# A change to a kernel

A Trainium2 kernel in raw Bass. Each change is traced through the code before it is run; then its result is given, and at the end why.

## The inputs

From the reference program:

~~~python
D_MODEL = 1024
BATCH = 1
SEQ = 256
DEPTH = 2
N_A = DEPTH // 2
N_B = DEPTH - N_A
N_DENSE = (DEPTH + 1) // 2
N_MOE = DEPTH // 2
GLA_HEADS = 4
GLA_DK = D_MODEL // 2 // GLA_HEADS
GLA_DV = D_MODEL // GLA_HEADS
GLA_QK = GLA_HEADS * GLA_DK
GLA_V = GLA_HEADS * GLA_DV
GLA_GATE_RANK = 16
GLA_GATE_NORM = 16.0
GLA_CHUNK = 64
GLA_IN = 2 * GLA_QK + GLA_V + GLA_GATE_RANK + GLA_V
SB_HEADS = 8
SB_HEAD_DIM = D_MODEL // SB_HEADS
SB_BLOCK = 128
FFN_DIM = 2816
N_EXPERTS = 8
TOP_K = 2
EXPERT_DIM = 3584
RMS_EPS = 1e-6
DEPTH_2 = 1
HEAD_DIM = 64
A_HEADS = D_MODEL // 128
B_HEADS = D_MODEL // 256
C_HEADS = D_MODEL // 256
A_DIM = A_HEADS * HEAD_DIM
B_DIM = B_HEADS * HEAD_DIM
C_DIM = C_HEADS * HEAD_DIM
D_MIX = A_DIM + B_DIM + C_DIM
IN_SPLITS = (A_DIM, A_DIM, A_DIM, A_HEADS, 2 * B_DIM, B_DIM, B_HEADS, B_HEADS, B_DIM, C_DIM, C_DIM, C_DIM, C_DIM)
IN_WIDTH = 3 * A_DIM + A_HEADS + 4 * B_DIM + 2 * B_HEADS + 4 * C_DIM
Q_BLOCK = 128
MLSTM_CHUNK = 64
EPS = 1e-6
def setup_inputs(seed=0):
    out = dict(first_inputs(seed))
    for name, value in second_inputs(seed + 1).items():
        if name != "x":
            out[name + "_2"] = value
    return out
def setup_inputs(seed=0):
    import zlib
    import numpy as np
    out = dict(_drawn_inputs(seed))
    spreads = {}
    factors = {'norm_mix_g_2': 2.69,
     'a_q_g_2': 4.95,
     'a_k_g_2': 6.463,
     'out_g_2': 3.938,
     'norm_ffn_g_2': 4.613,
     'ffn_conv_b_2': 4.601}
    for name, (base, spread) in spreads.items():
        noise = np.random.default_rng([zlib.crc32(name.encode()), seed]).standard_normal(out[name].shape)
        drawn = base * np.exp(spread * noise) if base else spread * noise
        out[name] = __import__('jax').numpy.asarray(drawn.astype(out[name].dtype))
    for name, factor in factors.items():
        out[name] = (out[name] * factor).astype(out[name].dtype)
    return out
~~~

## The kernel

This version passes the check below. Parts that the changes do not touch are left out, as marked.

~~~python
def build(nc, IN, out):
    import concourse.bass as bass
    from concourse import mybir
    from contextlib import ExitStack
    F32, F32R, I32 = mybir.dt.float32, mybir.dt.float32r, mybir.dt.int32
    ACT, ALU, AX = mybir.ActivationFunctionType, mybir.AluOpType, mybir.AxisListType
    P = 128
    _, S, D = IN["x"].shape
    TT = S // P
    KD = D // P
    EPS = 1e-6
    NEG = -1e30
    F1 = IN["ffn_w_gate"].shape[2]
    F2 = IN["w_down_2"].shape[1]
    _, NE, _, FE = IN["moe_w_gate"].shape
# ... lines 16 to 25 left out
    EJ = 512
    NEJ = FE // EJ
# ... lines 28 to 41 left out
    with ctx:
        def sb(name, shape, dt=F32):
            return ctx.enter_context(nc.sbuf_tensor(name, shape, dt))
        sems = {}
        def sg(name):
            if name not in sems:
                sems[name] = ctx.enter_context(nc.semaphore(name))
            return sems[name]
# ... lines 50 to 84 left out
        bank = [ctx.enter_context(nc.psum_tensor(f"bank{b}", [P, 512], F32)) for b in range(8)]
        ar_at = [0]
        def ar_reset(at=0):
# ... lines 88 to 95 left out
        at = [0, 0, 0]
# ... lines 97 to 238 left out
        def see(eng, label):
            b, n = turns[label]
            eng.wait_ge(full[b], n + 1)
            return bank[b]
# ... lines 243 to 338 left out
        class Hi(Split):
            def one(self, i):
# ... lines 341 to 346 left out
                nc.scalar.activation(wh[:, i % NW, :], raw[:, i % NR, :], ACT.Copy).then_inc(hi_ready[ph], 1)
# ... lines 348 to 355 left out
        for j in range(NEJ):
# ... lines 357 to 359 left out
        uorder += [("d", NEJ - 1, 0), ("d", NEJ - 1, 1)]
        UC = len(uorder)
# ... lines 362 to 427 left out
        xg = ar(KD * P).rearrange("p (k s) -> p k s", k=KD)
        xgh, xgl = xTh[:, :, 0:P], xTl[:, :, 0:P]
# ... lines 430 to 480 left out
        def _(sp):
# ... lines 482 to 490 left out
            def load_expert(c, e):
                kind, j, k = uorder[c % UC]
                ee = e + c // UC
                to, arrived = moe_raw(c)
                if kind == "d":
# ... lines 496 to 498 left out
                else:
                    src = IN["moe_w_gate" if kind == "g" else "moe_w_up"][0, bass.ds(ee, 1), k * (D // 2):(k + 1) * (D // 2),
# ... lines 501 to 682 left out
        def _(act):
# ... lines 684 to 686 left out
            def split_x(blocks, src=xT, written=None, to=xTh):
                for i, (lab, ix) in enumerate(blocks):
# ... lines 689 to 692 left out
                    A(V.activation(to[ix], src[ix], ACT.Copy), "xh_ready")
# ... lines 694 to 719 left out
            def query(b):
                A(V.activation(g["Q"][:, b * 512:(b + 1) * 512], see(act, ("q", b))[:, :], ACT.Copy, scale=GDK ** -0.5),
                  frees=("q", b))
                hi.upto(pos["q", b] + NW)
            def key(b):
                A(V.activation(g["K"][:, b * 512:(b + 1) * 512], see(act, ("k", b))[:, :], ACT.Copy), frees=("k", b))
# ... lines 726 to 738 left out
            def value(c, t):
                A(V.activation(gv[:, t, c * 512:(c + 1) * 512], see(act, ("v", c, t))[:, :], ACT.Copy), frees=("v", c, t))
# ... lines 741 to 752 left out
            value(0, 0)
            value(0, 1)
            value(1, 0)
            for t in range(TT):
                squares(t, 0)
            value(1, 1)
# ... lines 759 to 769 left out
            def ffn(f, conv):
                for j in range(NJ1):
# ... lines 772 to 781 left out
                        last_tap(0, gp)
                        hi.upto(min(pos[f, j, "g"] + NW, len(pieces) - 1))
                        gone(act, (f, j, "g"))
                        A(V.activation(f_sg[:, j % 2, :], f_cu[:, j % 2, 0:512], ACT.Silu), "silu_" + f)
                        last_tap(1, see(act, (f, j, "u")))
                    else:
                        if j >= 2:
                            act.wait_ge(sg("act_" + f), j - 1)
                        A(V.activation(f_sg[:, j % 2, :], gp[:, :], ACT.Silu), frees=(f, j, "g"))
                    hi.upto(min(pos[f, j, "g"] + NW, len(pieces) - 1))
                    act.wait_ge(sg("act_" + f), j + 1)
                    A(V.activation(acth[:, j % 2, :], f_act[:, j % 2, :], ACT.Copy), "acth_" + f)
                hi.upto(min(pos[f, NJ1 - 1, "d"] + NW - 1, len(pieces) - 1))
            split_x(quarters("n1"))
            hi.upto(pos[("wo", 1), 1] + NW)
            ffn("f1", False)
            norm(lambda t: [("f1", "acc", t, 0), ("f1", "acc", t, 1)])
            split_x(quarters("n2"), written="kv_x")
            hi.upto(pos["sk", 1])
            def value(c, t):
                A(V.activation(sv[:, t, c * 512:(c + 1) * 512], see(act, ("sv", c, t))[:, :], ACT.Copy), frees=("sv", c, t))
            for t in range(TT):
                value(0, t)
            hi.upto(pos[("sv", 0), 1] + NW)
            for b in range(4):
                A(V.activation(skT[:, 2 * b:2 * b + 2, :].rearrange("p h s -> p (h s)"), see(act, ("sk", b))[:, :], ACT.Copy),
                  frees=("sk", b))
                hi.upto(pos["sk", b] + NW)
            for t in range(TT):
                value(1, t)
                split_x(quarters("n2")[2 * t:2 * t + 2], xq)
            hi.upto(pos["sq", 3])
            def decays(hp):
                h2 = slice(2 * hp, 2 * hp + 2)
                for hd in (2 * hp, 2 * hp + 1):
                    A(V.activation(sE[:, hd, :], see(act, ("z", hd))[:, 0:384], ACT.Abs))
                A(V.activation(sE[:, h2, :], sE[:, h2, :], ACT.Exp, scale=-1.0))
            def logs(hp):
                h2 = slice(2 * hp, 2 * hp + 2)
                A(V.activation(sE[:, h2, :], sE[:, h2, :], ACT.Ln, bias=c_one), "sb_ln")
            for b in range(4):
                A(V.activation(sqT[:, 2 * b:2 * b + 2, :].rearrange("p h s -> p (h s)"), see(act, ("sq", b))[:, :],
                               ACT.Copy, scale=float(P) ** -0.5), frees=("sq", b))
                if b < 3:
                    hi.upto(pos["sq", b] + NW)
                if b:
                    decays(b - 1)
                if b == 2:
                    for hp in range(2):
                        logs(hp)
            decays(3)
            for hp in range(2, 4):
                logs(hp)
            for hd in range(SH):
                A(V.activation(sU[:, hd, :], see(act, ("stay", hd))[:, 0:384], ACT.Exp), frees=("stay", hd))
            split_x(head_pairs)
            hi.upto(pos["sq", 3] + NW)
            def moe_hi(at, c):
                s = (M0 + c) % NW
                src, arrived = moe_raw(c)
                act.wait_ge(arrived, at(16 * (PC // NRX), 16 * (c // NRX + 1)))
                if c >= NW:
                    act.wait_ge(sg("moe_used"), at(PC, c - NW + 1))
                V.activation(wh[:, s, :], src, ACT.Copy).then_inc(sg("hi_moe"), 1)
            def at_first(a, b):
                return b
            for c in range(2):
                released(act, N_PRE - NW + c)
                moe_hi(at_first, c)
            norm(lambda t: [("swo", 0, t), ("swo", 1, t)])
            for c in range(2, NW):
                released(act, N_PRE - NW + c)
                moe_hi(at_first, c)
            act.wait_ge(sg("rt_max"), 1)
# ... lines 856 to 866 stand in the diff
                        n = NEJ * i + j
                        act.wait_ge(sg("moe_Tfull"), at(2 * NEJ, n + 1))
                        V.activation(eactTh[:, 4 * (n % 2):4 * (n % 2) + 4, :], bank[4][:, :].rearrange("p (k s) -> p k s", k=4),
                                     ACT.Copy).then_inc(sg("moe_actTh"), 1)
                    for q, (kind, j, k) in enumerate(uorder):
                        c = UC * i + q
                        if kind == "g" and k == 1:
                            n = NEJ * i + j
                            act.wait_ge(sg("moe_used"), at(PC, c + 1))
                            act.wait_ge(sg("moe_act"), at(2 * NEJ, n + 1))
                            V.activation(esg[:, n % 2, :], bank[n % 2][:, :], ACT.Silu).then_inc(sg("moe_silu"), 1)
                        tail = (kind, j, k) == ("d", NEJ - 2, 1)
                        if kind == "g" and k == 1 and j >= 1:
                            actT_hi(j - 1)
                        if (kind, j, k) == ("d", NEJ - 2, 0):
                            actT_hi(NEJ - 1)
                        if kind == "d" and j == NEJ - 1:
                            if k == 0:
                                act.wait_ge(sg("moe_yfull"), at(2, i + 1))
                            else:
                                act.wait_ge(sg("moe_used"), at(PC, UC * (i + 1)))
# ... lines 888 to 893 stand in the diff
                            hi.upto(N_PRE + c + NW - PC)
                        if (kind, j, k) == ("g", 4, 1):
# ... lines 896 to 902 stand in the diff
                A(V.activation(junk, h[:, t, :], ACT.Square, accum_out=ssq[:, 2 * t:2 * t + 1]), "ssq_ready")
                act.wait_ge(sg("hg"), t + 1)
                A(V.activation(junk, xn[:, t, :], ACT.Square, accum_out=ssq[:, 2 * t + 1:2 * t + 2]), "ssq_ready")
            split_x(quarters("n4"))
            for c0, n, to in ((C_AV, AD, b_av), (C_BV, BD, b_bv), (C_BO, BD, b_bo), (C_CI, BD, b_ci), (C_CG, BD, b_cg)):
                act.dma_start(to, IN["b_in_2"][0:1, c0:c0 + n].to_broadcast([P, n])).then_inc(sg("tmb_in"), 16)
            hi.upto(pos["ak", 0])
            act.wait_ge(sg("c_pre"), 1)
            A(V.activation(m["Q"], m["Q"], ACT.Silu))
            A(V.activation(m["K"], m["E"], ACT.Sigmoid, scale=-1.0), "c_sig")
            A(V.activation(m["qt"], m["W"], ACT.Exp, scale=-1.0))
            A(V.activation(lbp, lbp, ACT.Exp), "c_lb")
            A(V.activation(m["qt"], m["qt"], ACT.Ln, bias=c_one), "c_ln")
            hi.upto(pos["ak", 1])
            act.wait_ge(sg("c_ls"), 1)
            A(V.activation(m["W"], m["W"], ACT.Exp), "c_exp")
            act.wait_ge(sg("c_mixd"), 1)
            A(V.activation(m["W"], m["W"], ACT.Ln), "c_ln2")
            act.wait_ge(sg("hl_A"), 1)
            def ahead(i):
                for nm in hl_pieces.get(i - 1, []):
                    if nm in pos:
                        hi.upto(pos[nm] + NW)
                if i == 4:
                    act.wait_ge(sg("row_abs"), 1)
                    A(V.activation(cS[0:72, :], cS[0:72, :], ACT.Exp, scale=-1.0))
                    A(V.activation(mS[0:72, :], mS[0:72, :], ACT.Exp, scale=-1.0))
            exps("hl", m, ahead)
            hi.upto(pos[("av",), 1] + NW)
            act.wait_ge(sg("aqk"), 1)
            A(V.activation(rs[:, 0:4 * S], aq.rearrange("p b s -> p (b s)"), ACT.Square))
            A(V.activation(rs[:, 4 * S:8 * S], ak.rearrange("p b s -> p (b s)"), ACT.Square), "qk_sq")
            A(V.activation(cS[0:72, :], cS[0:72, :], ACT.Ln, bias=c_one[0:72, :]))
            A(V.activation(mS[0:72, :], mS[0:72, :], ACT.Ln, bias=c_one[0:72, :]), "row_ln")
            for i in range(4):
                A(V.activation(rs[:, i * 512:(i + 1) * 512], see(act, ("qkss", i))[:, :], ACT.Ln, scale=1.0 / HD, bias=c_eps),
                  frees=("qkss", i))
            for i in range(2):
                A(V.activation(rs[:, i * 4 * S:(i + 1) * 4 * S], rs[:, i * 4 * S:(i + 1) * 4 * S], ACT.Exp, scale=-0.5), "qk_rstd")
            A(V.activation(cg[:, :, :], cg[:, :, :], ACT.Silu))
            for t in range(TT):
                gone(act, ("bvo", t))
            A(V.activation(bog[:, :, :], bog[:, :, :], ACT.Sigmoid), "gates")
            def probs(hd):
                act.wait_ge(sg("s_max"), hd + 1)
                for t in range(TT):
                    sl = sS[:, hd % 3, 0:P] if t == 0 else sS[:, hd % 3, P:3 * P]
                    k = hd * TT + t
                    A(V.activation(sl, sl, ACT.Exp, bias=nmx[:, k:k + 1], accum_out=asum[:, k:k + 1]), "s_exp")
            probs(0)
            for hd in range(AH):
                if hd + 1 < AH:
                    probs(hd + 1)
                if hd == 2:
                    hi.upto(pos[("w2", 1), 1])
                A(V.activation(pTs[:, hd % 2, :], see(act, ("pT", hd))[:, 0:384], ACT.Copy), frees=("pT", hd))
            act.wait_ge(sg("b_pre"), 12)
            A(V.activation(bc[:, :, :], bc[:, :, :], ACT.Silu), "b_act")
            act.wait_ge(sg("o_fox"), 1)
            A(V.activation(osq[:, 0:TT * AD].rearrange("p (t n) -> p t n", t=TT), o_all[:, :, 0:AD], ACT.Square))
            A(V.activation(osq[:, TT * AD:TT * (AD + BD)].rearrange("p (t n) -> p t n", t=TT), o_all[:, :, AD + BD:D], ACT.Square),
              "o_sq")
            mt = see(act, "mT")[:, :].rearrange("p (a t r) -> p a t r", a=2, t=TT)
            A(V.activation(em.rearrange("p (t h) -> p t h", t=TT), mt[:, 0, :, 0:BH], ACT.Exp, scale=-1.0))
            A(V.activation(iT.rearrange("p (t h) -> p t h", t=TT), mt[:, 1, :, 0:BH], ACT.Copy), frees="mT")
            for hd in range(BH):
                gone(act, ("P2", hd))
                for st in range(TT):
                    sl = Dm[:, hd % 2, 0:S] if st == 0 else Dm[:, hd % 2, S:384]
                    A(V.activation(sl, sl, ACT.Exp, bias=iT[:, st * BH + hd:st * BH + hd + 1]), "d_exp")
            split_x(quarters("yy", True)[0:2])
            act.wait_ge(sg("o_lstm"), 1)
            A(V.activation(osq[:, TT * (AD + BD):TT * D].rearrange("p (t n) -> p t n", t=TT), o_all[:, :, AD:AD + BD], ACT.Square),
              "o_sq")
# ... lines 977 to 983 left out
        def _(dve):
# ... lines 985 to 1258 left out
            C(V.tensor_tensor(cmp1, cmp1, cmp2, ALU.add))
            C(V.tensor_reduce(rank, cmp1, AX.X, ALU.add))
            C(V.tensor_scalar(selx, rank, 1.5, None, ALU.is_lt), "rt_sel")
            C(V.tensor_reduce(mx, lg, AX.X, ALU.max))
            C(V.tensor_tensor(ex, lg, bcast(mx, [P, TT, NE]), ALU.subtract), "rt_max")
            pp = see(dve, "pos")[:, 0:TT * NE].rearrange("p (t e) -> p t e", t=TT)
            C(V.scalar_tensor_tensor(lg, pp, 1.0, selx, ALU.add, ALU.mult), frees="pos")
            for k in range(2):
                C(V.tensor_scalar(pm[:, k * NE:(k + 1) * NE, :], lg.rearrange("p t e -> p e t"), -1.0 - P * k, None, ALU.add))
            iota2 = iota[:, :].unsqueeze(1).to_broadcast([P, TT, P])
            def onehot(u, value):
                pmu = pm[:, bass.ds(u, 1), :].rearrange("p a t -> p (a t)")
                V.tensor_tensor(oh, iota2, pmu.unsqueeze(2).to_broadcast([P, TT, P]), ALU.is_equal).then_inc(sg("moe_oh"), 1)
                dve.wait_ge(sg("moe_oh"), value)
            def gates_now(u):
                V.tensor_copy(gnow, gt[:, bass.ds(u, 1), :].rearrange("p a t -> p (a t)")).then_inc(sg("moe_gates"), 1)
            def gather_out(half, b, value):
                dve.wait_ge(sg("moe_xgfull"), value)
                V.tensor_tensor(xg[:, 4 * half:4 * half + 4, :], b[:, :].rearrange("p (k s) -> p k s", k=4),
                                cols("ffn_norm", KD + 4 * half, 4).unsqueeze(2).to_broadcast([P, 4, P]),
                                ALU.mult).then_inc(sg("moe_xg"), 1)
            def xg_lo(half, value):
                hs = slice(4 * half, 4 * half + 4)
                dve.wait_ge(sg("moe_xh"), value)
                V.tensor_tensor(xgl[:, hs, :], xg[:, hs, :], xgh[:, hs, :].bitcast(F32), ALU.subtract).then_inc(sg("moe_xl"), 1)
            onehot(0, 1)
            C(V.tensor_reduce(cmax[0:1, 0:1], see(dve, "cnt")[0:1, 0:NE], AX.X, ALU.max), frees="cnt")
            C(V.tensor_scalar(cmax[0:1, 1:2], cmax[0:1, 0:1], 60.5, float(NPAIR), ALU.is_gt, ALU.mult))
            C(V.tensor_copy(more_i[0:1, 0:1], cmax[0:1, 1:2]), "more_ready")
            tick("moe_act")
            tick("moe_act")
            tick("moe_h")
            for half in range(2):
                gather_out(half, bank[7 if half == 0 else 0], half + 1)
            for half in range(2):
                xg_lo(half, half + 1)
            dve.wait_ge(sg("rt_exp"), 1)
            C(V.tensor_tensor(ex, ex, selx, ALU.mult))
            C(V.tensor_reduce(exs, ex, AX.X, ALU.add))
            C(V.reciprocal(exs, exs))
            for k in range(2):
                C(V.tensor_tensor(gt[:, k * NE:(k + 1) * NE, :], ex.rearrange("p t e -> p e t"),
                                  exs.unsqueeze(1).to_broadcast([P, NE, TT]), ALU.mult))
            gates_now(0)
            for c in range(2, NW):
                moe_lo_one(at_first, c)
            def experts(at, more_follow):
                for i in range(2):
                    def actT_lo(j):
                        n = NEJ * i + j
                        ks = slice(4 * (n % 2), 4 * (n % 2) + 4)
                        dve.wait_ge(sg("moe_actTh"), at(2 * NEJ, n + 1))
                        V.tensor_tensor(eactTl[:, ks, :], bank[4][:, :].rearrange("p (k s) -> p k s", k=4),
                                        eactTh[:, ks, :].bitcast(F32), ALU.subtract).then_inc(sg("moe_actTl"), 1)
                    def weights_lo(q):
                        if UC * i + q + NW < PC or more_follow:
                            moe_lo_one(at, UC * i + q + NW)
                    for q, (kind, j, k) in enumerate(uorder[:-2]):
                        if kind == "g" and k == 1 and j >= 1:
                            actT_lo(j - 1)
                        if (kind, j, k) == ("d", NEJ - 2, 0):
                            actT_lo(NEJ - 1)
                        if kind == "u" and k == 1:
                            n = NEJ * i + j
                            dve.wait_ge(sg("moe_used"), at(PC, UC * i + q + 1))
                            dve.wait_ge(sg("moe_silu"), at(2 * NEJ, n + 1))
                            V.tensor_tensor(eact[:, n % 2, :], esg[:, n % 2, :], bank[2 + n % 2][:, :],
                                            ALU.mult).then_inc(sg("moe_act"), 1)
                        weights_lo(q)
                        if not more_follow and UC * i + q + NW >= PC:
                            lo.upto(N_PRE + UC * i + q + NW - PC)
                        if kind == "u" and k == 1 and j == 4:
                            dve.wait_ge(sg("moe_ohfull"), at(2, i + 1))
                            V.tensor_copy(ghot, bank[7][:, S:S + 1]).then_inc(sg("moe_ghot"), 1)
# ... lines 1333 to 1347 stand in the diff
                        hs = h[:, t, half * 512:(half + 1) * 512]
                        V.tensor_tensor(hs, hs, bank[(7, 4, 5, 6)[q]][:, :], ALU.add).then_inc(sg("moe_h"), 1)
                    weights_lo(UC - 2)
                    weights_lo(UC - 1)
            more = pairs(dve, experts)
            dve.wait_ge(sg("fg_in"), 16)
            for t in range(TT):
                dve.wait_ge(sg("moe_h"), more * 8 + (8 * NPAIR + 1 - (TT - 1 - t)))
                C(V.tensor_tensor(xn[:, t, :], h[:, t, :], fgain, ALU.mult), "hg")
            def both_means(t):
                a, b = slice(2 * t, 2 * t + 1), slice(2 * t + 1, 2 * t + 2)
                dve.wait_ge(sg("ssq_ready"), ssqs[0] + 2 * (t + 1))
                C(V.tensor_scalar(ms[:, a], ssq[:, a], 1.0 / D, EPS, ALU.mult, ALU.add))
                C(V.tensor_scalar(ms[:, b], ssq[:, b], 1.0 / D, None, ALU.mult))
                C(V.scalar_tensor_tensor(ms[:, b], ms[:, a], EPS, ms[:, b], ALU.mult, ALU.add), "ms_ready")
            def scale_both(t):
                root()
                C(V.tensor_scalar(xn[:, t, :], xn[:, t, :], rstd[:, 2 * t + 1:2 * t + 2], None, ALU.mult), "xn_ready")
            both_means(0)
            scale_both(0)
            both_means(1)
            ssqs[0] += 2 * TT
            tile_first("n4", [(xT, "norm_mix_g_2", 0)], lambda: scale_both(1))
            for t in range(TT):
                C(V.scalar_tensor_tensor(h[:, t, :], h[:, t, :], rstd[:, 2 * t:2 * t + 1], fgain, ALU.mult, ALU.mult))
            lo.upto(N_PRE + NW - 1)
            dve.wait_ge(sg("mix_zero"), 1)
            def fm_bias(dst, lab, nm, r0):
                C(V.tensor_tensor(dst, see(dve, lab)[:, :].rearrange("p (e s) -> p e s", e=2),
                                  bcast(cols(nm, r0, 2), [P, 2, S]), ALU.add), frees=lab)
            q3 = m["Q"].rearrange("p (e s) -> p e s", e=2)
            f3 = m["E"].rearrange("p (e s) -> p e s", e=2)
            fm_bias(q3, ("cqf", 0), "cqf_b", 0)
            lo.upto(pos["aq", 1])
            fm_bias(f3, ("cqf", 1), "cqf_b", 2)
            lbl = cols("lb_logits_2", 0, 2)
            C(V.tensor_tensor(lbp, lbl, lbl, ALU.subtract))
            C(V.scalar_tensor_tensor(m["W"], m["E"], -1.0, m["E"], ALU.mult, ALU.max), "c_pre")
            dve.wait_ge(sg("c_lb"), 1)
            C(V.reciprocal(lb1, lbp))
            C(V.tensor_tensor(lbp, lbp, lb1, ALU.mult))
            C(V.tensor_tensor(lbp, lbp, lbp, ALU.subtract))
            C(V.tensor_scalar(lbp, lbp, 0.0, None, ALU.max))
            C(V.tensor_scalar(lb1, lbp, -1.0, 1.0, ALU.mult, ALU.add))
            dve.wait_ge(sg("c_ln"), 1)
            C(V.scalar_tensor_tensor(m["A"], m["E"], 0.0, m["qt"], ALU.min, ALU.subtract))
            C(V.tensor_scalar(m["W"], m["A"], -1.0, 80.0, ALU.mult, ALU.min), "c_ls")
            C(V.memset(m["E"], 0.0))
            C(V.memset(m["qt"], 0.0))
            dve.wait_ge(sg("c_exp"), 1)
            for b in range(2):
                bs = slice(b * S, (b + 1) * S)
                C(V.tensor_scalar(m["W"][:, bs], m["W"][:, bs], lbp[:, b:b + 1], lb1[:, b:b + 1], ALU.mult, ALU.add))
                C(V.tensor_scalar(m["K"][:, bs], m["K"][:, bs], lb1[:, b:b + 1], None, ALU.mult))
            tick("c_mixd")
            dve.wait_ge(sg("c_ln2"), 1)
            C(V.tensor_tensor(m["A"], m["A"], m["W"], ALU.add), "hl_A")
            rw = slice(0, 72)
            dve.wait_ge(sg("tmb_in"), 16 * 5)
            for t in range(TT):
                ps = see(dve, ("cig", t))
                C(V.tensor_tensor(ci[:, t, :], ps[:, 0:BD], b_ci, ALU.add), "ci")
                C(V.tensor_tensor(cg[:, t, :], ps[:, BD:2 * BD], b_cg, ALU.add), frees=("cig", t))
            def projections(i):
                for nm in hl_pieces.get(i, []):
                    if nm == "rows":
                        for lab in ("cf", "bi", "bf"):
                            see(dve, lab)
                        C(V.memset(xT[:, 0:5, :], 0.0))
                        for lab, dst, k in (("cf", ncS, 0), ("bi", iF, 1), ("bf", nM, 2)):
                            C(V.tensor_scalar(dst[rw, :], see(dve, lab)[rw, 0:S], vT[rw, 0, R_G + 2 + k:R_G + 3 + k], None, ALU.add),
                              frees=lab)
                        C(V.scalar_tensor_tensor(cS[rw, :], ncS[rw, :], -1.0, ncS[rw, :], ALU.mult, ALU.max))
                        C(V.scalar_tensor_tensor(mS[rw, :], nM[rw, :], -1.0, nM[rw, :], ALU.mult, ALU.max), "row_abs")
# ... lines 1422 to 1529 left out
        def _(pe):
            T = nc.tensor
            def take(label):
# ... lines 1533 to 1535 left out
                return bank[b]
# ... lines 1537 to 1595 left out
            def out_proj(nm, between={}):
                def part(c, t, half):
                    lab, i = (nm, c, t), pos[(nm, c), half]
                    ps = take(lab) if half == 0 else bank[turns[lab][0]]
# ... lines 1600 to 1732 left out
            def ffn(f):
                def down(j):
# ... lines 1735 to 1738 left out
                    for t in range(TT):
                        for half in range(2):
                            lab = (f, "acc", t, half)
                            ps = take(lab) if j == 0 else bank[turns[lab][0]]
# ... lines 1743 to 1768 left out
                gone(pe, ("sk", hd // 2))
                gone(pe, ("sq", hd // 2))
                ps = take(("z", hd))
                T.matmul(ps[:, 0:S], skT[:, hd, 0:P], sqT[:, hd, :], start=True, stop=True)
                done(T.matmul(ps[:, S:384], skT[:, hd, P:S], sqT[:, hd, P:S], start=True, stop=True), ("z", hd))
            def sums(hd):
                pe.wait_ge(sg("sb_keep"), hd + 1)
                ps = take(("stay", hd))
                T.matmul(ps[:, 0:384], ident[:, :], sU[:, hd, :], start=True, stop=False)
                T.matmul(ps[:, 0:P], nafter[:, :], sT[:, hd, 0:P], start=False, stop=False)
                T.matmul(ps[:, P:S], nafter[:, :], sT[:, hd, P:S], start=False, stop=False)
                T.matmul(ps[:, P:S], nones, sT[:, hd, S:384], start=False, stop=False)
                done(T.matmul(ps[:, S:384], nafter[:, :], sT[:, hd, S:384], start=False, stop=True), ("stay", hd))
            for b in range(4):
                fm(("sq", b), b == 0)
                if b:
                    for hd in (2 * b - 2, 2 * b - 1):
                        scores(hd)
            pe.wait_ge(sg("masks2"), 1)
            pe.wait_ge(sg("nones"), 1)
            sums(0)
            for hd in (SH - 2, SH - 1):
                scores(hd)
            for hd in range(1, SH):
                sums(hd)
            for c in range(2):
                for t in range(TT):
                    gone(pe, ("sv", c, t))
            for hp in range(SH // 2):
                ps = take(("so", hp))
                for i in range(2):
                    hd = 2 * hp + i
                    pe.wait_ge(sg("sb_wm"), hd + 1)
                    vs = slice(hd * P, (hd + 1) * P)
                    T.matmul(ps[:, i * S:i * S + P], sv[:, 0, vs], sU[:, hd, 0:P], start=True, stop=True)
                    T.matmul(ps[:, i * S + P:(i + 1) * S], sv[:, 0, vs], sU[:, hd, P:S], start=True, stop=False)
                    ins = T.matmul(ps[:, i * S + P:(i + 1) * S], sv[:, 1, vs], sU[:, hd, S:384], start=False, stop=True)
                done(ins, ("so", hp))
            out_proj("swo")
            norm("n3")
            pe.wait_ge(sg("rt_in"), 16)
            ps = take("lg")
            for t in range(TT):
                x_done("n3", [t])
                for k in range(KD):
                    ins = T.matmul(ps[:, t * NE:(t + 1) * NE], xT[:, k, t * P:(t + 1) * P], wrt[:, k, :],
                                   start=(k == 0), stop=(k == KD - 1))
            done(ins, "lg")
            pe.wait_ge(sg("rt_sel"), 1)
            ps = take("pos")
            T.matmul(ps[:, 0:NE], before3[:, 0, :], selx[:, 0, :], start=True, stop=True)
            T.matmul(ps[:, NE:2 * NE], before3[:, 1, :], selx[:, 0, :], start=True, stop=False)
            done(T.matmul(ps[:, NE:2 * NE], before3[:, 0, :], selx[:, 1, :], start=False, stop=True), "pos")
            ps = take("cnt")
            T.matmul(ps[:, 0:NE], before3[:, 1, :], selx[:, 0, :], start=True, stop=False)
            done(T.matmul(ps[:, 0:NE], before3[:, 1, :], selx[:, 1, :], start=False, stop=True), "cnt")
            for b in range(8):
                pe.wait_ge(freed[b], uses_before_moe[b])
            def gather(half, b):
                for k in range(4):
                    kk = 4 * half + k
                    for t in range(TT):
                        ins = T.matmul(b[:, k * P:(k + 1) * P], xn[:, t, kk * P:(kk + 1) * P], oh[:, t, :],
                                       start=(t == 0), stop=(t == TT - 1))
                ins.then_inc(sg("moe_xgfull"), 1)
            pe.wait_ge(sg("moe_oh"), 1)
            gather(0, bank[7])
            gather(1, bank[0])
            def used(ins):
                ins.then_inc(sg("moe_used"), 1)
            def experts(at, more_follow):
                def here(c, k):
                    moe_split(pe, at, c)
                    return of(wh, M0 + c, k), of(wl, M0 + c, k)
# ... lines 1843 to 1848 stand in the diff
                                ins = mm3(b[:, :], xgh[:, kk, :], xgl[:, kk, :], h_[:, k, :], l_[:, k, :], kk == 0, kk == KD - 1)
                            used(ins)
                    def transposed(j):
                        n = NEJ * i + j
                        pe.wait_ge(sg("moe_act"), at(2 * NEJ, n + 3))
                        for k in range(4):
                            ins = T.transpose(bank[4][:, k * P:(k + 1) * P], eact[:, n % 2, k * P:(k + 1) * P], ident[:, :])
                        ins.then_inc(sg("moe_Tfull"), 1)
                    def down(j, between=None):
                        n = NEJ * i + j
                        pe.wait_ge(sg("moe_actTl"), at(2 * NEJ, n + 1))
                        for part in range(2):
                            if part and between is not None:
                                between()
                            h_, l_ = here(UC * i + upos["d", j, part], 2)
                            for k in range(2):
                                kk = 4 * (n % 2) + 2 * part + k
                                for half in range(2):
                                    hs = slice(half * 512, (half + 1) * 512)
                                    ins = mm3(bank[5 + half][:, :], eactTh[:, kk, :], eactTl[:, kk, :], h_[:, k, hs], l_[:, k, hs],
                                              j == 0 and part == 0 and k == 0, False)
                            used(ins)
                    def last_down():
                        n = NEJ * i + NEJ - 1
                        pe.wait_ge(sg("moe_actTl"), at(2 * NEJ, n + 1))
                        for half in range(2):
                            hs = slice(half * 512, (half + 1) * 512)
                            for part in range(2):
                                h_, l_ = here(UC * i + upos["d", NEJ - 1, part], 2)
                                for k in range(2):
                                    kk = 4 * (n % 2) + 2 * part + k
                                    ins = mm3(bank[5 + half][:, :], eactTh[:, kk, :], eactTl[:, kk, :], h_[:, k, hs], l_[:, k, hs],
                                              False, part == 1 and k == 1)
                                if half:
                                    used(ins)
                            if half == 0:
                                ins.then_inc(sg("moe_yfull"), 1)
                    def scatter(t, half, b):
                        hs = slice(half * 512, (half + 1) * 512)
# ... lines 1888 to 1894 stand in the diff
                        gate_up(bank[n % 2], "g", j)
                        if j == 1:
                            pe.wait_ge(sg("moe_h"), at(8, 4 * i + 1))
                        if j:
                            transposed(j - 1)
                        gate_up(bank[2 + n % 2], "u", j)
                        if j == NEJ - 1:
                            down(j - 1, lambda: transposed(NEJ - 1))
                        elif j:
                            down(j - 1)
                        if j == 3:
                            pe.wait_ge(sg("moe_gates"), at(2, i + 1))
                            for t in range(TT):
                                T.transpose(bank[7][:, t * P:(t + 1) * P], oh[:, t, :], ident[:, :])
                            for t in range(TT):
                                ins = T.matmul(bank[7][:, S:S + 1], oh[:, t, :], gnow[:, t:t + 1], start=(t == 0), stop=(t == TT - 1))
                            ins.then_inc(sg("moe_ohfull"), 1)
# ... lines 1912 to 1923 stand in the diff
            pe.wait_ge(sg("more_ready"), 1)
            for pair in range(NPAIR - 2):
                experts(lambda a, b: pair * a + b, True)
            more = pe.value_load(more_i[0:1, 0:1], min_val=0, max_val=NPAIR)
            with pe.Fori(0, more + 1) as again:
                experts(lambda a, b: again * a + ((NPAIR - 2) * a + b), True)
            experts(lambda a, b: more * a + ((NPAIR - 1) * a + b), False)
            pe.wait_ge(sg("moe_h"), more * 8 + (8 * NPAIR + 1))
            norm("n4")
            x_first()
            tm(("cig",), [0])
            x_rest()
            tm(("cig",), [1])
            for b in range(2):
                fm(("cqf", b))
            def rows():
                pe.wait_ge(sg("ws_in"), 96)
                for i, nm in enumerate(("cf", "bi", "bf")):
                    ps = take(nm)
                    for k in range(KD):
                        ins = T.matmul(ps[0:72, 0:S], ws[:, k, WS0[i]:WS0[i] + 72], xT[:, k, :], start=(k == 0), stop=(k == KD - 1))
                    done(ins, nm)
            def project(i):
                for nm in hl_pieces.get(i, []):
                    if nm == "rows":
                        rows()
                    elif nm[0] == "av":
                        tm(("av",), [nm[1]])
                    else:
                        fm(nm)
            levels("hl", m, False, project, lambda: pe.wait_ge(sg("hl_A"), 1))
            tm(("bvo",), [0])
            pe.wait_ge(sg("qk_sq"), 1)
            for i in range(4):
                done(T.matmul(take(("qkss", i))[:, :], pair64[:, :], rs[:, i * 512:(i + 1) * 512], start=True, stop=True),
                     ("qkss", i))
            tm(("bvo",), [1])
            pe.wait_ge(sg("ci"), TT)
            for t in range(TT):
                ps = take(("co", t))
                for hd in range(CH):
                    b, hf = hd // 2, hd % 2
                    o = ps[:, hd * HD:(hd + 1) * HD]
                    cs = slice(hd * HD, (hd + 1) * HD)
                    if t:
                        T.matmul(o, m["crs"][:, hf * 256 + b * P:hf * 256 + (b + 1) * P], ci[:, 0, cs], start=True, stop=False)
                    ins = T.matmul(o, m["att"][:, hf, (2 * t + b) * P:(2 * t + b + 1) * P], ci[:, t, cs], start=(t == 0), stop=True)
                done(ins, ("co", t))
            pe.wait_ge(sg("qk_n"), 2)
            pe.wait_ge(sg("c_rows"), 1)
            ao = [take(("ao", t)) for t in range(TT)]
            def fox_scores(hd):
                b, r = hd // 2, slice(64 * (hd % 2), 64 * (hd % 2) + 64)
                ps = take(("s", hd))
                for t in range(TT):
                    o, ks = (ps[:, 0:P], slice(0, P)) if t == 0 else (ps[:, P:3 * P], slice(0, S))
                    T.matmul(o, aq[r, b, t * P:(t + 1) * P], ak[r, b, ks], start=True, stop=False)
                    ins = T.matmul(o, sel[r, hd, :], ncS[r, ks], start=False, stop=True)
                done(ins, ("s", hd))
            def fox_values(hd):
                gone(pe, ("pT", hd))
                cs = slice(hd * HD, (hd + 1) * HD)
                i0 = T.matmul(ao[0][:, cs], pTs[:, hd % 2, 0:P], av[:, 0, cs], start=True, stop=True)
                T.matmul(ao[1][:, cs], pTs[:, hd % 2, P:S], av[:, 0, cs], start=True, stop=False)
                i1 = T.matmul(ao[1][:, cs], pTs[:, hd % 2, S:384], av[:, 1, cs], start=False, stop=True)
                if hd == AH - 1:
                    done(i0, ("ao", 0))
                    done(i1, ("ao", 1))
            def fox_transposes(hd):
                ps = take(("pT", hd))
                pe.wait_ge(sg("s_exp"), TT * (hd + 1))
                for i in range(3):
                    ins = T.transpose(ps[:, i * P:(i + 1) * P], sS[:, hd % 3, i * P:(i + 1) * P], ident[:, :])
# ... lines 1997 to 2050 left out
def kernel(**inputs):
# ... lines 2052 to 2057 left out
    for name, a in inputs.items():
        a = np.ascontiguousarray(a)
        arrays[f"in_{name}"] = a
        aps[name] = nc.dram_tensor(f"in_{name}", a.shape, mybir.dt.from_np(a.dtype), kind="ExternalInput").ap()
    shape = inputs["x"].shape
    out = nc.dram_tensor("out_0", shape, mybir.dt.float32, kind="ExternalOutput").ap()
# ... lines 2064 to 2066 left out
~~~

## The check

Each version is built for the chip and then run in the instruction-level simulator with its race detector on. The run must end, and the outputs must be finite and agree with the reference within bounds. A version can fail by a data race, a semaphore race, a deadlock, NaN or inf, wrong values, a read of memory that it has not written, or a refusal by the build. The simulator fills memory that was never written with NaN and refuses most reads of bytes that still belong to an earlier tile.

## Change 1, to the kernel above

~~~diff
--- before.py
+++ after.py
@@ -856,11 +856,11 @@
             A(V.activation(ex[:, :, :], ex[:, :, :], ACT.Exp), "rt_exp")
             act.dma_start(fgain, IN["final_norm"].rearrange("(a d) -> a d", a=1).to_broadcast([P, D])).then_inc(sg("fg_in"), 16)
             act.wait_ge(sg("more_ready"), 1)
-            def xg_hi(value):
-                for half in range(2):
-                    act.wait_ge(sg("moe_xg"), value + half)
-                    V.activation(xgh[:, 4 * half:4 * half + 4, :], xg[:, 4 * half:4 * half + 4, :], ACT.Copy).then_inc(sg("moe_xh"), 1)
-            xg_hi(1)
+            def xg_hi(half, value):
+                act.wait_ge(sg("moe_xg"), value)
+                V.activation(xgh[:, 4 * half:4 * half + 4, :], xg[:, 4 * half:4 * half + 4, :], ACT.Copy).then_inc(sg("moe_xh"), 1)
+            for half in range(2):
+                xg_hi(half, half + 1)
             def experts(at, more_follow):
                 for i in range(2):
                     def actT_hi(j):
@@ -888,6 +888,8 @@
                             act.wait_ge(sg("moe_ghot"), at(2, i + 1))
                             V.activation(eyh[:, k * 512:(k + 1) * 512], bank[5 + k][:, :], ACT.Copy,
                                          scale=ghot).then_inc(sg("moe_yh"), 1)
+                            if k == 1:
+                                xg_hi(1, at(4, 2 * i + 4))
                         if c + NW < PC or more_follow:
                             moe_hi(at, c + NW)
                         else:
@@ -896,7 +898,7 @@
                             act.wait_ge(sg("moe_ohfull"), at(2, i + 1))
                             V.activation(ohT[:, :], bank[7][:, 0:S], ACT.Copy).then_inc(sg("moe_ohT"), 1)
                         if tail:
-                            xg_hi(at(4, 2 * i + 3))
+                            xg_hi(0, at(4, 2 * i + 3))
             more = pairs(act, experts, hi)
             for t in range(TT):
                 act.wait_ge(sg("moe_h"), more * 8 + (8 * NPAIR + 1 - (TT - 1 - t)))
@@ -1333,15 +1335,15 @@
                             gates_now(at(2, i + 1))
                             onehot(at(2, i + 1), at(2, i + 2))
                         if (kind, j, k) == ("d", NEJ - 2, 1):
-                            for half in range(2):
-                                gather_out(half, bank[7] if half == 0 else bank[(NEJ * (i + 1)) % 2], at(4, 2 * i + 3 + half))
-                            for half in range(2):
-                                xg_lo(half, at(4, 2 * i + 3 + half))
+                            gather_out(0, bank[7], at(4, 2 * i + 3))
+                            xg_lo(0, at(4, 2 * i + 3))
                     for half in range(2):
                         hs = slice(half * 512, (half + 1) * 512)
                         dve.wait_ge(sg("moe_yh"), at(4, 2 * i + half + 1))
                         V.scalar_tensor_tensor(eyl[:, hs], bank[5 + half][:, :], ghot, eyh[:, hs].bitcast(F32),
                                                ALU.mult, ALU.subtract).then_inc(sg("moe_yl"), 1)
+                    gather_out(1, bank[(NEJ * (i + 1) + 1) % 2], at(4, 2 * i + 4))
+                    xg_lo(1, at(4, 2 * i + 4))
                     for q in range(4):
                         t, half = q % 2, q // 2
                         dve.wait_ge(sg("moe_scfull"), at(8, 4 * i + q + 1))
@@ -1843,6 +1845,8 @@
                 for i in range(2):
                     def gate_up(b, kind, j):
                         for half in range(2):
+                            if kind == "g" and j == 0:
+                                pe.wait_ge(sg("moe_xl"), at(4, 2 * i + 1 + half))
                             h_, l_ = here(UC * i + upos[kind, j, half], 4)
                             for k in range(4):
                                 kk = 4 * half + k
@@ -1888,7 +1892,6 @@
                         T.matmul(b[:, :], ohT[:, t * P:(t + 1) * P], eyh[:, hs], start=True, stop=False)
                         T.matmul(b[:, :], ohT[:, t * P:(t + 1) * P], eyl[:, hs],
                                  start=False, stop=True).then_inc(sg("moe_scfull"), 1)
-                    pe.wait_ge(sg("moe_xl"), at(4, 2 * i + 2))
                     for j in range(NEJ):
                         n = NEJ * i + j
                         pe.wait_ge(sg("moe_act"), at(2 * NEJ, n + 1))
@@ -1912,12 +1915,12 @@
                     pe.wait_ge(sg("moe_oh"), at(2, i + 2))
                     pe.wait_ge(sg("moe_ohT"), at(2, i + 1))
                     gather(0, bank[7])
-                    gather(1, bank[(NEJ * (i + 1)) % 2])
                     last_down()
-                    pe.wait_ge(sg("moe_xg"), at(4, 2 * i + 4))
+                    pe.wait_ge(sg("moe_xg"), at(4, 2 * i + 3))
                     pe.wait_ge(sg("moe_yl"), at(4, 2 * i + 1))
                     scatter(0, 0, bank[7])
                     scatter(1, 0, bank[4])
+                    gather(1, bank[(NEJ * (i + 1) + 1) % 2])
                     pe.wait_ge(sg("moe_yl"), at(4, 2 * i + 2))
                     scatter(0, 1, bank[5])
                     scatter(1, 1, bank[6])
~~~

### Trace

1. The hunks, in order.
 - ACT prologue: `xg_hi(half, value)` now handles one half. The first calls are (0, 1) and (1, 2), on `moe_xg` and `moe_xh`.
 - ACT step ("d", 6, 1): adds `xg_hi(1, at(4, 2 * i + 4))` after the second `eyh`.
 - ACT tail step: only `xg_hi(0, at(4, 2 * i + 3))` remains.
 - DVE: `gather_out(0)` and `xg_lo(0)` stay at ("d", 5, 1). Half 1 moves after both `eyl`, reading `bank[(NEJ*(i+1)+1) % 2]`.
 - PE `gate_up`: waits `moe_xl >= at(4, 2i+1+half)` for g, j == 0. The old whole wait of 2i+2 before the loop is removed.
 - PE tail: `gather(1)` moves after `scatter(1, 0, bank[4])` and changes bank. The `moe_xg` wait falls from 2i+4 to 2i+3.

2. Constants. FE = 3584 and EJ = 512, so NEJ = 7. The gate bank is n % 2 and the up bank is 2 + n % 2, with n = 7i + j. For i=0 the last gate (n=6) uses bank 0 and the next expert's first gate (n=7) uses bank 1. The new gather bank is (7+1)%2 = 0. For i=1 the last gate (n=13) uses bank 1, the new gather bank is 15%2 = 1, and the next pair's n=0 uses bank 0. The gather bank is therefore always the one just finished by the last gate, and PE and DVE name it with the same expression.

3. Counts. The prologue leaves `moe_xg`, `moe_xh` and `moe_xl` at 2, and each expert adds 2 to each, half 0 first. Expert i=0 waits `moe_xl` 1 and 2. After it, the values 3 and 4 exist, and i=1 waits 3 and 4. The pair ends at 6, and the next pair's i=0 waits 4+1 and 4+2. `moe_xgfull` rises by PE in order half 0 (2i+3), half 1 (2i+4), which matches `gather_out`. Each of these counters has one incrementing engine, so no other engine's increment can meet a wait.

4. Is bank 0 free when `gather(1)` writes it at i=0? The last reader of the n=6 gate is ACT `Silu`, which increments `moe_silu`. DVE's product waits for that and increments `moe_act` to 2+7 = 9. `transposed(6)` waits `at(14, 9)` before its transposes, and `gather(1)` is later on PE. At i=1, n=13 gives 16 in the same way. Closed by `pe.wait_ge(sg("moe_act"), at(2 * NEJ, n + 3))`.

5. Who overwrites that bank next? For i=0 it is gate n=8 (j=1), on bank 0. Before it, gate n=7 half 1 waits `moe_xl >= 4`. That comes from `xg_lo(1)`, which waits `moe_xh` 4, from ACT, which waits `moe_xg` 4, from the `gather_out(1)` that reads bank 0. Gate n=7 half 0 may start at `moe_xl >= 3`, but writes bank 1, whose n=5 reader is covered by `moe_act >= 8`. No conflict in the steady state.

6. The first expert is different: the prologue gathers half 1 into bank 0, and gate n=0 also writes bank 0. Half 0 now waits only `moe_xl >= 1`. Could `gather_out(1, bank[0])` still be reading? DVE's order is `gather_out(0)`, `gather_out(1)`, `xg_lo(0)`, `xg_lo(1)`. The chain for value 1 is `moe_xg` 1, `moe_xh` 1, `xg_lo(0)`, and no semaphore in it names `gather_out(1)`. What remains is queue order. The Trainium skill's PSUM page calls the VectorE queue strict FIFO, and its VectorE page says the next op, if it is held, does not start until the pipe of the previous one empties. That page also warns that this is no data-visibility fence for a same-engine read after write. Here the hazard is a finished read before another engine's write. `gather_out(1)` has consumed all of bank 0 before `xg_lo(0)` completes, and `moe_xl` 1 fires when `xg_lo(0)` completes. This edge is thinner than the old one but ordered by the in-order queue and the wait for `moe_xl` 1.

7. Does the simulator's detector accept such an edge? The printed code has one more test of it: the DVE copy `ghot` reads bank 7, then `gates_now` and `onehot` follow with no wait, and PE writes bank 7 in `gather(0, bank[7])` after `moe_oh` and `moe_ohT` only. The DVE read there is ordered by a later DVE increment, so in-order completion is credited on this engine. Together with step 6 this removes the suspicion.

8. Operand halves. Gate half 0 reads `kk = 4 * half + k`, that is 0 to 3, of `xgh` and `xgl`, written by `xg_hi(0)` and `xg_lo(0)`, before `moe_xl` 2i+1. ACT or DVE may then be writing slices 4 to 7 only. Half 1 waits for 2i+2. The `u` matmuls and later j follow on PE, after both waits.

9. Overwriting `xgh` and `xgl`: `xg_hi(0)` waits `moe_xg` 2i+3, behind `gather(0)`, which PE issues after every gate and up of the expert. MATMULs complete in program order, so those reads have ended. Half 1 is later still. Overwriting `xg[:, 4:8]`: its previous ACT read is before the `moe_xh` that `xg_lo(1)` waited for, and its DVE read is before the `moe_xl` that PE's gate half 1 waited for, ahead of a `moe_used` that DVE waits for. `xg_lo(1)` reading `xg` after DVE's own write is ordered through `moe_xg` and `moe_xh`.

10. Lowered `moe_xg` wait. `scatter(0, 0, bank[7])` needs only `gather_out(0)` to have left bank 7, which is value 2i+3. Bank 4 was last read by `actT_lo(6)`, covered by `moe_actTl` in `last_down`. Banks 5 and 6 are guarded by `moe_yl` 2i+2, unchanged.

11. Is there a cycle in the tail? PE: `gather(0)`, `last_down`, wait `moe_xg` 2i+3, wait `moe_yl` 2i+1, two scatters, `gather(1)`, wait `moe_yl` 2i+2. ACT: `xg_hi(0)`, `eyh` 0, `eyh` 1, `xg_hi(1)`. DVE: `gather_out(0)`, `xg_lo(0)`, `eyl` 0, `eyl` 1, `gather_out(1)`, `xg_lo(1)`, adds. `eyh` 0 needs `moe_yfull` and `eyh` 1 needs all `moe_used`, both from `last_down`, which needs none of the moved work. `eyl` needs only `eyh`. `gather_out(1)` needs `gather(1)`, which needs `eyl` 0. `xg_hi(1)` needs `gather_out(1)`. The adds need scatters, and scatters need no add of this expert. ACT's `moe_hi` for c+NW is delayed behind `xg_hi(1)`, but `last_down` uses pieces split NW steps earlier. No cycle.

12. `oh` and `xn` for the later `gather(1)`: `oh` is rewritten at j == 4 of the next expert, after `moe_ohfull`, whose matmuls are later on PE. `xn` is rewritten by DVE after the last expert, past `gather_out(1)`, which waited for the gather.

13. After the experts, PE waits `moe_h` at `more * 8 + (8 * NPAIR + 1)`. Those adds are issued on DVE after `gather_out(1)` and `xg_lo(1)`, and the latter waited for ACT's `xg_hi(1)`. Banks 0 and 1, `xg` and the halves are quiet by then. The SP and other-engine lines for this region are left out; totals of every counter are unchanged.

14. Legality: the new reads of PSUM are by VectorE with one PSUM input, `gather(1)` stays in one bank, and its four column groups each finish before the next starts, so clearing bits harms none. No storage is added.

15. Weighing: no fault was found. The riskiest new access is gate n=0 half 0 writing bank 0 after `moe_xl >= 1`, closed by `xg_lo(0)` standing behind `gather_out(1)` on the in-order VectorE queue. The forecast is a pass, with that edge as the main residual risk.

Verdict before the run: it passes the check (chance of passing: 88 in 100).

### Result

The version passed the check.

## Why change 1 passed

A near version failed with a data race:

~~~text
PsumBankConflict: PSUM bank conflict (core 0): DVE READ(bank1) and the earlier PE WRITE(bank1) both use PSUM bank 1, partitions 0-31, and nothing orders them: the earlier instruction is PE instruction #3193 and engine DVE is only synchronized with PE instructions through #3177.
Prior Instruction I-10335 :  PE Matmult out=[dt.float32@bank1_set:[[512, 128], [1, 512]]] in=[dt.float32r@wh_set+7680:[[8192, 128], [1, 512]], dt.float32r@xTl_set+768:[[2048, 128], [1, 128]]] start_tensor_calc=False stop_tensor_calc=False tile_size=(128, 128) tile_position=(0, 0)  update:S[moe_used]++1
[cut]
~~~

From that version to this one:

~~~diff
--- before.py
+++ after.py
@@ -1343,5 +1343,5 @@
                         V.scalar_tensor_tensor(eyl[:, hs], bank[5 + half][:, :], ghot, eyh[:, hs].bitcast(F32),
                                                ALU.mult, ALU.subtract).then_inc(sg("moe_yl"), 1)
-                    gather_out(1, bank[(NEJ * (i + 1)) % 2], at(4, 2 * i + 4))
+                    gather_out(1, bank[(NEJ * (i + 1) + 1) % 2], at(4, 2 * i + 4))
                     xg_lo(1, at(4, 2 * i + 4))
                     for q in range(4):
@@ -1921,5 +1921,5 @@
                     scatter(0, 0, bank[7])
                     scatter(1, 0, bank[4])
-                    gather(1, bank[(NEJ * (i + 1)) % 2])
+                    gather(1, bank[(NEJ * (i + 1) + 1) % 2])
                     pe.wait_ge(sg("moe_yl"), at(4, 2 * i + 2))
                     scatter(0, 1, bank[5])
~~~

The change splits the wait for the gathered tokens: gate piece `half` now waits only for `moe_xl` at `at(4, 2 * i + 1 + half)`. So the next expert's first gate can start before `gather_out(1)` has read its bank. Expert i=0 ends, and the next gate is n=7 on `bank[n % 2]`, bank 1. The version gathers half 1 into `bank[(NEJ * (i + 1) + 1) % 2]`, bank 0; for i=1 it is bank 1 while the next pair opens on bank 0. That bank is next written by gate j=1, behind the second piece's `moe_xl` wait, which follows `gather_out(1)`.

The near version gathered into bank 1 at i=0, the bank gate n=7 writes. Its message shows this: the PE write has operand `xTl_set+768`, which at 256 columns per k is kk=3, the last matmul of half 0, updating `moe_used`; the DVE read of bank 1 is likely `gather_out(1)`. Nothing after `moe_xl` 3 orders them.

Before the change the same parity was safe, because `pe.wait_ge(sg("moe_xl"), at(4, 2 * i + 2))` stood ahead of the whole gate loop. The rule, from the PSUM page and the message, is that two engines on one bank and quadrant must be ordered. A chip run of either version is not run.

The trace in hindsight. The forecast was right. Steps 2 and 5 decided it: the gather uses the bank the next gate does not, and that bank is rewritten only after `moe_xl` 4. Step 15 instead ranks the prologue's bank 0 as riskiest, yet the near version failed on the bank choice.

Step 7 is false in "after `moe_oh` and `moe_ohT` only": PE also passes `moe_act` 9 in `transposed(6)` at i=0 before `gather(0)`. That too is a later DVE increment than the `ghot` copy, so the inference stands. The pass settles, for the simulator, step 6's doubt whether `moe_xl` 1 covers the earlier read of bank 0. Step 11 relied on split pieces whose NW value is left out.

To carry over. When a whole-tile wait is split into halves so a consumer can start early, check which PSUM bank the first half writes against the bank the late half is still being read from, for both loop parities and the prologue.
